# A change to a kernel

A Trainium2 kernel in raw Bass. Each change is traced through the code before it is run; then its result is given, and at the end why.

## The inputs

From the reference program:

~~~python
D_MODEL = 1024
BATCH = 1
SEQ = 256
DEPTH = 2
NORM_EPS = 1e-6
D_FF = 2816
FFN_RES_SCALE = 0.5
CONV_K = 4
SSD_HEADS = 16
SSD_HEAD_DIM = 64
SSD_WIDTH = SSD_HEADS * SSD_HEAD_DIM
SSD_GROUPS = 2
SSD_STATE = 128
SSD_CHUNK = 128
SSD_XBC = SSD_WIDTH + 2 * SSD_GROUPS * SSD_STATE
LRU_WIDTH = 1024
LRU_BLOCKS = 16
LRU_BLOCK_DIM = LRU_WIDTH // LRU_BLOCKS
LRU_C = 8.0
HYB_IN = SSD_WIDTH + SSD_XBC + SSD_HEADS + LRU_WIDTH + LRU_WIDTH
HYB_SPLITS = (SSD_WIDTH,
              SSD_WIDTH + SSD_XBC,
              SSD_WIDTH + SSD_XBC + SSD_HEADS,
              SSD_WIDTH + SSD_XBC + SSD_HEADS + LRU_WIDTH)
HYB_OUT = SSD_WIDTH + LRU_WIDTH
DIFF_HEADS = 8
DIFF_HEAD_DIM = 64
DIFF_WIDTH = DIFF_HEADS * 2 * DIFF_HEAD_DIM
Q_BLOCK = 128
ROPE_THETA = 500000.0
ROT_DIM = DIFF_HEAD_DIM // 4
N_EVEN = (DEPTH + 1) // 2
N_ODD = DEPTH // 2
kernel_name = "hybrid_ssd_rglru_diffattn_macaron"
~~~

The reference program's inputs, by name, type and shape:

~~~text
x: float32 [1, 256, 1024]
norm_ff1: float32 [2, 1024]
ffn1_gate: float32 [2, 1024, 2816]
ffn1_up: float32 [2, 1024, 2816]
ffn1_down: float32 [2, 2816, 1024]
norm_mix: float32 [2, 1024]
norm_ff2: float32 [2, 1024]
ffn2_gate: float32 [2, 1024, 2816]
ffn2_up: float32 [2, 1024, 2816]
ffn2_down: float32 [2, 2816, 1024]
hyb_w_in: float32 [1, 1024, 4624]
ssd_conv_w: float32 [1, 4, 1536]
ssd_conv_b: float32 [1, 1536]
ssd_dt_bias: float32 [1, 16]
ssd_a_log: float32 [1, 16]
ssd_d: float32 [1, 16]
ssd_norm: float32 [1, 1024]
lru_conv_w: float32 [1, 4, 1024]
lru_conv_b: float32 [1, 1024]
lru_w_ra: float32 [1, 16, 64, 64]
lru_b_ra: float32 [1, 1024]
lru_w_ix: float32 [1, 16, 64, 64]
lru_b_ix: float32 [1, 1024]
lru_lambda: float32 [1, 1024]
hyb_w_out: float32 [1, 2048, 1024]
dif_w_qkv: float32 [1, 1024, 3072]
dif_lq1: float32 [1, 64]
dif_lk1: float32 [1, 64]
dif_lq2: float32 [1, 64]
dif_lk2: float32 [1, 64]
dif_subln: float32 [1, 128]
dif_w_o: float32 [1, 1024, 1024]
final_norm: float32 [1024]
~~~

## The kernel

This version passes the check below. Parts that the changes do not touch are left out, as marked.

~~~python
import math
from contextlib import ExitStack
import numpy as np
import concourse.bass as bass
from concourse import mybir
P = 128
D, T, FF = 1024, 256, 2816
DT, FT = D // P, FF // P
TC = T // P
F32, F32R, BF16 = mybir.dt.float32, mybir.dt.float32r, mybir.dt.bfloat16
ALU, ACT, AX = mybir.AluOpType, mybir.ActivationFunctionType, mybir.AxisListType.X
EPS = 1e-6
RING = 4
WARM = 11
KD = FT // 2
SLOT = KD * P
XBC, LW = 1536, 1024
NX, NL = XBC // P, LW // P
HEADS, HD = 16, 64
AH = 8
# ... lines 21 to 28 left out
for _name, _n in (("norm_ff1", 16), ("norm_mix", 16), ("norm_ff2", 16), ("final_norm", 8), ("ssd_conv_w", 4 * NX),
                  ("ssd_conv_b", NX), ("lru_conv_w", 4 * NL), ("lru_conv_b", NL), ("lru_b_ra", NL), ("lru_b_ix", NL),
                  ("lru_lambda", NL), ("ssd_norm", 8), ("ssd_d", 8), ("dif_subln", 1)):
# ... lines 32 to 35 left out
for _name, _n in (("ones", P), ("ident", P), ("tri", P), ("neg", P), ("rot", P), ("cos", T), ("sin", T)):
# ... lines 37 to 39 left out
def norm_weight(phases, n):
    if n == len(phases):
        return VEC["final_norm"]
    kind, i = phases[n]
    if kind == "ffn":
        return VEC["norm_ff1" if i % 2 == 0 else "norm_ff2"] + DT * (i // 2)
    return VEC["norm_mix"] + DT * (0 if kind == "hyb" else 1)
def trunk(nc, a, out, phases=PHASES):
    ctx = ExitStack()
    with ctx:
        def sb(name, shape, dt=F32):
            return ctx.enter_context(nc.sbuf_tensor(name, shape, dt))
        def sem(name):
            return ctx.enter_context(nc.semaphore(name))
        raw = sb("raw", [P, RING, SLOT])
        whi = sb("whi", [P, RING, SLOT], F32R)
        wlo = sb("wlo", [P, RING, SLOT], F32R)
        h = sb("h", [P, DT, T])
        xn = sb("xn", [P, DT, 2, T], F32R)
        hid = sb("hid", [P, FT, 2, T], F32R)
        rb = sb("rb", [P, T])
        rms = sb("rms", [P, T])
        sq = sb("sq", [P, T])
        sumsq = sb("sumsq", [P, T])
        vec = sb("vec", [P, NVEC])
        con = sb("con", [P, NCON])
        eps = sb("eps", [P, 1])
# ... lines 67 to 72 stand in the diff
        def cst(name):
            lo_, hi_ = CON[name]
            return con[:, lo_:hi_]
        ones = cst("ones")
        s_vec = sem("s_vec")
        s_ones = sem("s_ones")
        s_const = sem("s_const")
        s_x = [sem(f"s_x{i}") for i in range(4)]
        s_eps = sem("s_eps")
        s_raw = [sem(f"s_raw{i}") for i in range(RING)]
        s_whi = sem("s_whi")
        s_wlo = sem("s_wlo")
        s_blk = sem("s_blk")
        s_h = sem("s_h")
        s_hr = sem("s_hr")
# ... lines 88 to 109 left out
        for kind, _ in phases:
            first.append(first[-1] + PAIRS[kind])
        def hidden_before(n):
            return FT * sum(1 for kind, _ in phases[:n] if kind == "ffn")
# ... lines 114 to 118 left out
        rb2 = rb[:].unsqueeze(1).to_broadcast([P, 2, T])
        def tile_of(buf, s, k):
            return buf[:, s, 0:k * P].rearrange("p (k m) -> p k m", k=k)
        def load(sp, b, s, src, k, ring_full=True):
            if ring_full and not (isinstance(b, int) and b < RING):
                sp.wait_ge(s_wlo, b - RING + 1)
            sp.dma_start(tile_of(raw, s, k), src).then_inc(s_raw[s], 16)
        def load_x(sp, i):
            tiles = slice(2 * i, 2 * i + 2)
            sp.dma_start(h[:, tiles, :], a["xT"].rearrange("(d p) t -> p d t", p=P)[:, tiles, :]).then_inc(s_x[i], 16)
# ... lines 129 to 186 left out
        def read_out(eng, pair):
# ... lines 188 to 190 left out
            kind, j = phases[n][0], pair - first[n]
            inner = {"ffn": FT, "hyb": 18, "att": 12}[kind]
            if j >= inner:
                eng.wait_ge(s_h, DT * n + (j - inner + 1) * (2 if kind == "att" else 1))
            elif kind == "ffn":
                eng.wait_ge(s_gu, hidden_before(n) + j + 1)
            else:
                eng.wait_ge(s_pr if kind == "hyb" else s_qkv, j + 1)
# ... lines 199 to 222 left out
        def input_sums(dve):
            dve.wait_ge(s_xsq, DT // 2)
            dve.tensor_tensor(xsq[:, 0:4, :], xsq[:, 0:4, :], xsq[:, 4:8, :], ALU.add).then_inc(s_xadd, 1)
            dve.wait_ge(s_xadd, 1)
            dve.tensor_tensor(xsq[:, 0:2, :], xsq[:, 0:2, :], xsq[:, 2:4, :], ALU.add).then_inc(s_xadd, 1)
            dve.wait_ge(s_xadd, 2)
            dve.tensor_tensor(sumsq[:], xsq[:, 0, :], xsq[:, 1, :], ALU.add).then_inc(s_xadd, 1)
        def squares_before(n):
            return n - 1
        def residual_square(pool, n, d):
# ... lines 233 to 242 left out
            pool.tensor_tensor(sumsq[:], sumsq[:], sq[:], ALU.add).then_inc(s_acc, 1)
# ... lines 244 to 261 left out
        def token_rms(act, n):
# ... lines 263 to 265 left out
            act.activation(rms[:], sums_bank(n), ACT.Sqrt, scale=1.0 / D, bias=eps[:, 0:1]).then_inc(s_rms, 1)
# ... lines 267 to 270 left out
        def add_residual(dve, n, d, acc, scale):
            dve.wait_ge(s_acc, DT * squares_before(n) + d + 1)
            dve.scalar_tensor_tensor(h[:, d, :], acc, scale, h[:, d, :], ALU.mult, ALU.add).then_inc(s_h, 1)
# ... lines 274 to 276 left out
        def ffn_sync(sp, n, i):
            gate, up, down = ffn_matrices(i)
            b0 = 2 * first[n]
            def gate_up(it, ring_full):
                for s in range(RING):
                    c = it * (2 * P) + (s // 2) * P
                    load(sp, it * RING + (b0 + s), s,
                         (gate, up)[s % 2][:, bass.ds(c, P)].rearrange("(k p) m -> p k m", p=P), DT, ring_full)
            if n == 0:
                gate_up(0, False)
                sp.dma_start(con[:, 0:P], a["con"][:, 0:P]).then_inc(s_ones, 16)
                gate_up(1, True)
                sp.dma_start(con[:, P:NCON], a["con"][:, P:NCON]).then_inc(s_const, 16)
                sp.dma_start(heads[:], a["heads"]).then_inc(s_const, 16)
            with sp.Fori(2 if n == 0 else 0, FT // 2) as it:
                gate_up(it, True)
            with sp.Fori(0, DT // 2) as it:
                for s in range(RING):
                    rows = down[(s % 2) * KD * P:(s % 2 + 1) * KD * P, :]
                    load(sp, it * RING + (b0 + 2 * FT + s), s,
                         rows[:, bass.ds(it * (2 * P) + (s // 2) * P, P)].rearrange("(k p) m -> p k m", p=P), KD)
        def ffn_tensor(pe, n, i):
# ... lines 299 to 304 left out
            def down(p, g, need=None):
                for m in range(2):
                    multiply_wide(pe, p * 2 + m, 2 * g + m, KD, hid, m * KD, wide(0, g), start=m == 0, stop=m == 1,
# ... lines 308 to 324 left out
        def ffn_scalar(act, n, i, before):
# ... lines 326 to 332 left out
            def hidden_hi(q, g, j):
                act.wait_ge(s_hu, q + 1)
                act.activation(hid[:, bass.ds(j, 1), 0, :].rearrange("p a t -> p (a t)"), hu[:, g, :],
# ... lines 336 to 366 left out
        def ffn_vector(dve, n, i, before):
            p0, hb = first[n], hidden_before(n)
            def merge(p, q, g, early=False):
# ... lines 370 to 373 left out
                dve.tensor_tensor(gu[:, g, :, :], wide_parts(g)[0], cor[:, g, :, :], ALU.add).then_inc(s_gu, 1)
# ... lines 375 to 381 left out
            def hidden_lo(q, g, j):
                dve.wait_ge(s_hhi, q + 1)
                v = hid[:, bass.ds(j, 1), :, :].rearrange("p a b t -> p (a b) t")
# ... lines 385 to 421 left out
        def down_out(dve, n, d):
# ... lines 423 to 427 left out
            dve.scalar_tensor_tensor(h[:, d, :], acc[:, T:2 * T], 0.5, h[:, d, :], ALU.mult, ALU.add).then_inc(s_hr, 1)
            dve.wait_ge(s_hr, hidden_before(n) // FT * DT + d + 1)
            dve.scalar_tensor_tensor(h[:, d, :], acc[:, 0:T], 0.5, h[:, d, :], ALU.mult, ALU.add).then_inc(s_h, 1)
# ... lines 431 to 433 left out
        s_wdt = sem("s_wdt")
        s_pr = sem("s_pr")
        s_cv = sem("s_cv")
        s_tap = sem("s_tap")
        s_xc = sem("s_xc")
        s_dtp = sem("s_dtp")
        s_spx = sem("s_spx")
        s_spe = sem("s_spe")
        s_spu = sem("s_spu")
        s_spl = sem("s_spl")
        s_sp = sem("s_sp")
        s_cs = sem("s_cs")
        s_tokp = sem("s_tokp")
        s_tok = sem("s_tok")
        s_cbp = sem("s_cbp")
# ... lines 449 to 456 stand in the diff
        s_yr = sem("s_yr")
        s_sz = sem("s_sz")
        s_yg = sem("s_yg")
        s_ysq = sem("s_ysq")
        s_ysum = sem("s_ysum")
        s_yrms = sem("s_yrms")
        s_yrb = sem("s_yrb")
        s_ybc = sem("s_ybc")
        s_yn = sem("s_yn")
        s_gp = sem("s_gp")
        s_gs = sem("s_gs")
        s_ix = sem("s_ix")
        s_at = sem("s_at")
        s_v = sem("s_v")
        s_mu = sem("s_mu")
# ... lines 472 to 477 left out
        s_blo = sem("s_blo")
        def grid(at, n, width=T):
            return arena[:, at:at + n * width].rearrange("p (n t) -> p n t", n=n)
        xbc = grid(0, NX)
        xtok = grid(3072, TC, LW)
        sz = grid(5120, NL)
        lh = grid(7168, NL)
        lrw = arena[:, 7168:9216].rearrange("p (t g m) -> p t g m", t=NL, g=2)
        lx_hi = grid(9216, 4)
        lr, li, la = grid(10240, 4), grid(11264, 4), grid(12288, 4)
        pad = arena[:, 13312:13312 + 4 * (T + 3)].rearrange("p (b m t) -> p b m t", b=2, m=2)
        cbm = grid(14348, 2, 3 * P)
        seg = grid(15116, 2, 3 * P)
        seg_z = grid(6400, 2, 3 * P)
# ... lines 492 to 497 stand in the diff
        lam8 = small[:, 80:88]
        lt = [small[:, 88 + 8 * k:96 + 8 * k] for k in range(6)]
        arms = small[:, 136:138]
        yrms = small[:, 150:154].rearrange("p (g c) -> p g c", g=2)
        yrb = small[:, 154:158].rearrange("p (g c) -> p g c", g=2)
        ident, tri = cst("ident"), cst("tri")
        def seg_of(hd):
            m = hd // 2
            return (seg if m % 2 == 0 else seg_z if m < 4 else seg_p)[:, hd % 2, :]
        def gate_of(k):
            return xbc[:, 8 + 2 * k:10 + 2 * k, :] if k < 2 else sz[:, 2 * k - 4:2 * k - 2, :]
        def lx(t):
            return xbc[:, 8 + t, :] if t < 4 else lx_hi[:, t - 4, :]
        CONV = [8, 9, 10, 11, 0, 1, 2, 3, 4, 5, 6, 7]
        ROUNDED_BY_VECTOR = (15, 16)
        OUT_BLOCKS = [(0, 0), (1, 0), (0, 1), (1, 1)] + [(d, q) for d in range(2, DT) for q in range(2)]
        def column(name, c):
            return vec[:, VEC[name] + c:VEC[name] + c + 1]
        CB_BANK = (6, 2)
        def conv_tile(ct):
            if ct < NX:
                return xbc[:, CONV[ct], :], "ssd_conv", NX, CONV[ct]
            return lx(ct - NX), "lru_conv", NL, ct - NX
        def hyb_weights(pool):
            pool.memset(arena[:, 7168:9216], 0.0).then_inc(s_zero, 1)
            pool.wait_ge(s_zero, 1)
            for g, name in enumerate(("lru_w_ra", "lru_w_ix")):
                w = a[name][0].rearrange("(t q) i j -> q i t j", q=2)
                for q in range(2):
                    pool.dma_start(lrw[64 * q:64 * q + 64, :, g, 64 * q:64 * q + 64], w[q]).then_inc(s_hw, 16)
            pool.dma_start(wdt, a["hyb_w_in"][0][:, COL_DT:COL_DT + HEADS].rearrange("(k p) m -> p k m", p=P)
                           ).then_inc(s_hw, 16)
        def hyb_sync(sp, n, i):
            b = 2 * first[n]
# ... lines 532 to 538 stand in the diff
                load(sp, b, b % RING, w_out[q * LW:(q + 1) * LW, d * P:(d + 1) * P]
                     .rearrange("(k p) m -> p k m", p=P), DT)
                b += 1
        def hyb_tensor(pe, n, i):
            p0 = first[n]
            def dt_product():
                pe.wait_ge(s_wdt, 1)
                for k in range(DT):
                    mm = pe.matmul(banks[3][0:HEADS, 0:T], wdt[:, k, :], h[:, k, :], start=k == 0, stop=k == DT - 1)
                mm.then_inc(s_dtp, 1)
            def rows_to_tokens():
                pe.wait_ge(s_cs, 1)
                for k, r in enumerate((DTR[:, 0:P], DTR[:, P:T], NCS[:, 0:P], NCS[:, P:T], ECS[:, 0:P])):
                    mm = pe.transpose(banks[3][:, 16 * k:16 * k + 16], r, ident[0:HEADS, 0:HEADS])
                mm.then_inc(s_tokp, 1)
            def c_dot_b():
                pe.wait_ge(s_xc, 4)
                pe.wait_ge(s_rms, n + 1)
                for g in range(2):
                    bm, cm, out_ = xbc[:, 8 + g, :], xbc[:, 10 + g, :], banks[CB_BANK[g]]
                    pe.matmul(out_[:, 0:T], bm[:, 0:P], cm, start=True, stop=True)
                    pe.matmul(out_[:, T:T + P], bm[:, P:T], cm[:, P:T], start=True, stop=True).then_inc(s_cbp, 1)
            def x_to_tokens(g):
                pe.wait_ge(s_xc, 6 + 2 * g)
                if g >= 2:
                    pe.wait_ge(s_xt, g - 1)
                elif g == 1:
                    pe.wait_ge(s_cb, 2)
                for c in range(TC):
                    for m in range(2):
# ... lines 569 to 579 stand in the diff
                pe.wait_ge(s_xt, t // 2 + 1)
                if t and q == 0:
                    pe.wait_ge(s_yr, t)
                o = banks[6][64 * q:64 * q + 64, :]
                v = seg_of(hd)
                pe.matmul(o[:, 0:T], xtok[:, 0, HD * hd:HD * hd + HD], v[:, 0:T], start=True, stop=False)
                pe.matmul(o[:, P:T], xtok[:, 1, HD * hd:HD * hd + HD], v[:, T:3 * P], start=False,
                          stop=True).then_inc(s_y, 1)
            def lru_gates(t):
                if t == 0:
                    pe.wait_ge(s_hw, 80)
                pe.wait_ge(s_tap, 3 * (NX + t - t % 2) + 5 + t % 2)
                if t == 0:
                    pe.wait_ge(s_xt, 4)
                if t >= 2:
                    pe.wait_ge(s_gs, 2 * (t - 1))
                o = banks[3 + t % 2]
                pe.matmul(o[:, 0:T], lrw[:, t, 0, :], lx(t), start=True, stop=True)
                pe.matmul(o[:, T:2 * T], lrw[:, t, 1, :], lx(t), start=True, stop=True).then_inc(s_gp, 1)
            def group_sums(g):
                pe.wait_ge(s_ysq, 2 * g + 2)
                if g:
                    pe.wait_ge(s_gs, 2 * NL)
                for c in range(TC):
                    for k in range(4):
                        mm = pe.matmul(banks[2 + g][:, T + c:T + c + 1],
                                       sz[:, 4 * g + k, c * P:(c + 1) * P], ones[:, 0:1], start=k == 0, stop=k == 3)
                mm.then_inc(s_ysum, 1)
            def group_scale(g):
                pe.wait_ge(s_yrb, g + 1)
                if g:
                    pe.wait_ge(s_yn, 4)
                for c in range(TC):
                    mm = pe.matmul(banks[2][:, c * P:(c + 1) * P], yrb[:, g, c:c + 1].to_broadcast([P, P]), ident,
                                   start=True, stop=True)
                mm.then_inc(s_ybc, 1)
            after = {s: [] for s in range(18)}
            after[0] += [dt_product]
            after[5] += [c_dot_b]
            after[6] += [rows_to_tokens]
# ... lines 620 to 626 stand in the diff
            after[14] += [lambda: group_sums(0)]
            after[16] += [lambda: group_scale(0)]
            after[16] += [lambda: group_sums(1)]
            after[17] += [lambda: group_scale(1)]
            for j in range(18):
                read_out(pe, p0 + j - 2)
                for m in range(2):
                    b = 2 * (p0 + j) + m
                    multiply(pe, b, b % RING, DT, xn, 0, half(p0 + j, m),
                             need=(lambda t: pe.wait_ge(s_xlo, DT * n + t + 1)) if j + m == 0 else None)
                if j == 0:
                    token_sums(pe, n)
                for task in after[j]:
                    task()
            def ready(t):
                pe.wait_ge(s_ylo if t < 8 else s_blo, t % 8 + 1)
            for k, (d, q) in enumerate(OUT_BLOCKS):
# ... lines 644 to 646 left out
                multiply(pe, b, b % RING, DT, hid, 8 * q, half(p0 + 18 + d, 0), start=q == 0, stop=q == 1,
                         need=ready if d == 0 else None)
        def hyb_scalar(act, n, i, before):
            p0 = first[n]
            def conv_first(j):
                act.wait_ge(s_pr, j + 1)
                for m in range(2):
                    o, name, _, c = conv_tile(2 * j + m)
                    k3 = (NX if name == "ssd_conv" else NL) * 3
                    act.activation(o, pad[:, j % 2, m, 3:3 + T], ACT.Identity, scale=column(name + "_w", k3 + c),
                                   bias=column(name + "_b", c)).then_inc(s_cv, 1)
            def conv_silu(j):
                for m in range(2):
                    act.wait_ge(s_tap, 6 * j + 5 + m)
                    o = conv_tile(2 * j + m)[0]
                    act.activation(o, o, ACT.Silu).then_inc(s_xc, 1)
            def softplus_exp():
                act.wait_ge(s_spx, 2)
                act.activation(E_, X_, ACT.Abs).then_inc(s_spe, 1)
                act.activation(lt[1], lt[0], ACT.Abs).then_inc(s_spe, 1)
                act.wait_ge(s_spe, 2)
                act.activation(E_, E_, ACT.Exp, scale=-1.0).then_inc(s_spe, 1)
                act.activation(lt[1], lt[1], ACT.Exp, scale=-1.0).then_inc(s_spe, 1)
                act.activation(arms[0:HEADS, 0:1], heads[:, 1:2], ACT.Exp).then_inc(s_spe, 1)
            def softplus_ln():
                act.wait_ge(s_spu, 2)
# ... lines 673 to 680 stand in the diff
                    act.wait_ge(s_hl, 4)
                o = banks[3 + t % 2]
                act.activation(lr[:, t % 4, :], o[:, 0:T], ACT.Sigmoid, bias=column("lru_b_ra", t)).then_inc(s_gs, 1)
                act.activation(li[:, t % 4, :], o[:, T:2 * T], ACT.Sigmoid,
                               bias=column("lru_b_ix", t)).then_inc(s_gs, 1)
            def decays_of_lru(k):
                act.wait_ge(s_gs, 8 * k + 8)
                for t in range(4 * k, 4 * k + 4):
                    act.activation(la[:, t % 4, :], lr[:, t % 4, :], ACT.Exp, scale=nlam8[:, t:t + 1]).then_inc(s_at, 1)
                act.wait_ge(s_at, 8 * k + 4)
                for t in range(4 * k, 4 * k + 4):
                    act.activation(lr[:, t % 4, :], lr[:, t % 4, :], ACT.Tanh, scale=lam8[:, t:t + 1]).then_inc(s_at, 1)
            def mult_of_lru(k):
                act.wait_ge(s_v, 3 * k + 2)
                act.activation(lr[:, :, :], lr[:, :, :], ACT.Sqrt, scale=SQRT_UP).then_inc(s_mu, 1)
# ... lines 696 to 701 left out
                v = gate_of(k)
                act.activation(v, v, ACT.Gelu_apprx_tanh).then_inc(s_gl, 1)
            def lru_hi(k):
                act.wait_ge(s_yb, k + 1)
                for m in range(2):
                    act.activation(hid[:, 8 + 2 * k + m, 0, :], gate_of(k)[:, m, :], ACT.Copy).then_inc(s_bhi, 1)
            def group_rms(g):
                act.wait_ge(s_ysum, g + 1)
                act.activation(yrms[:, g, :], banks[2 + g][:, T:T + TC], ACT.Sqrt, scale=1.0 / 512,
                               bias=eps[:, 0:1]).then_inc(s_yrms, 1)
            def y_hi(t):
                act.wait_ge(s_yn, t + 1)
                act.activation(hid[:, t, 0, :], xbc[:, t, :], ACT.Copy).then_inc(s_yhi, 1)
            todo = {s: [] for s in range(20)}
            for j in range(6):
# ... lines 717 to 723 stand in the diff
            todo[2] += [softplus_exp]
            todo[3] += [softplus_ln]
            for k, s in enumerate((11, 12, 15)):
                todo[s] += [lambda k=k: gates(2 * k), lambda k=k: gates(2 * k + 1)]
            todo[12] += [lambda: decays_of_lru(0)]
            todo[13] += [lambda: silu_z(0)]
            todo[14] += [lambda: mult_of_lru(0)]
            todo[16] += [lambda: decays_of_lru(1)]
            todo[17] += [lambda: gelu(0), lambda: group_rms(0)]
            todo[18] += [lambda: group_rms(1), lambda: mult_of_lru(1), lambda: gelu(1)]
            todo[18] += [lambda: lru_hi(0)] + [lambda t=t: y_hi(t) for t in range(4)]
            todo[19] += [lambda t=t: y_hi(t) for t in range(4, 8)]
            todo[19] += [lambda: lru_hi(1), lambda: gelu(2), lambda: gelu(3)]
            for s in range(20):
# ... lines 738 to 753 left out
        def hyb_vector(dve, n, i, before):
# ... lines 755 to 763 left out
            def conv_taps(j):
                for k in (2, 1, 0):
                    for m in range(2):
# ... lines 767 to 771 left out
                        else:
                            dve.wait_ge(s_tap, 6 * j + 2 * (2 - k) + m - 1)
                        dve.scalar_tensor_tensor(o, pad[:, j % 2, m, k:k + T], column(name + "_w", k * step + c), o,
                                                 ALU.mult, ALU.add).then_inc(s_tap, 1)
            def dt_weights():
                dve.wait_ge(s_hw, 80)
                w = norm_weight(phases, n)
                dve.tensor_tensor(wdt, wdt, vec[:, w:w + DT].unsqueeze(2).to_broadcast([P, DT, HEADS]),
                                  ALU.mult).then_inc(s_wdt, 1)
                dve.memset(pad[:, :, :, 0:3], 0.0).then_inc(s_wdt, 1)
            def softplus_args():
                dve.wait_ge(s_dtp, 1)
                link(dve.tensor_tensor(X_, banks[3][0:HEADS, 0:T], rb[0:HEADS, :], ALU.mult))
                dve.tensor_scalar(X_, X_, heads[:, 0:1], None, ALU.add).then_inc(s_spx, 1)
                dve.tensor_scalar(lt[0], vec[:, VEC["lru_lambda"]:VEC["lru_lambda"] + NL], -1.0, None,
                                  ALU.mult).then_inc(s_spx, 1)
            def softplus_u():
                dve.wait_ge(s_spe, 5)
                dve.tensor_scalar(U_, E_, 1.0, None, ALU.add).then_inc(s_spu, 1)
                dve.tensor_scalar(lt[2], lt[1], 1.0, None, ALU.add).then_inc(s_spu, 1)
                dve.wait_ge(s_spu, 2)
            def softplus_ratio(u, d, m):
                link(dve.tensor_scalar(d, u, -1.0, None, ALU.add))
                link(dve.tensor_scalar(m, d, 0.0, None, ALU.is_equal))
                link(dve.tensor_tensor(d, d, m, ALU.add))
                link(dve.reciprocal(d, d))
            def softplus_end(x, e, l, d, m, out_):
                link(dve.tensor_tensor(l, l, m, ALU.add))
                link(dve.tensor_tensor(e, e, d, ALU.mult))
                link(dve.tensor_tensor(l, l, e, ALU.mult))
                link(dve.scalar_tensor_tensor(out_, x, 0.0, l, ALU.max, ALU.add))
            def steps_of_dt():
                dve.wait_ge(s_spl, 2)
                softplus_end(X_, E_, L_, D_, M_, DTR)
                link(dve.tensor_scalar(DTA, DTR, arms[0:HEADS, 0:1], -1.0, ALU.mult, ALU.mult))
# ... lines 807 to 811 left out
            def sums_of_dt():
                for c in range(TC):
                    link(dve.tensor_tensor_scan(cs[:, c * P:(c + 1) * P], ones[0:HEADS, :], DTA[:, c * P:(c + 1) * P],
                                                0.0, ALU.mult, ALU.add))
                link(dve.tensor_scalar(NCS, cs, -1.0, None, ALU.mult))
                dve.tensor_scalar(ECS[:, 0:P], cs[:, 0:P], -1.0, cs[:, P - 1:P], ALU.mult, ALU.add).then_inc(s_cs, 1)
            def take_tok():
                dve.wait_ge(s_tokp, 1)
                dve.tensor_copy(tok, banks[3][:, 0:80]).then_inc(s_tok, 1)
                dve.wait_ge(s_tok, 1)
            def take_cb(g):
                dve.wait_ge(s_cbp, g + 1)
                for c in (0, 2):
                    link(dve.tensor_tensor(cbm[:, g, c * P:(c + 1) * P], banks[CB_BANK[g]][:, c * P:(c + 1) * P], tri,
                                           ALU.mult))
                dve.tensor_copy(cbm[:, g, P:T], banks[CB_BANK[g]][:, P:T]).then_inc(s_cb, 1)
            def take_x(g):
                dve.wait_ge(s_xtp, g + 1)
                src = banks[(4, 2)[g % 2]][:, :].rearrange("p (c q e) -> p c q e", c=TC, q=4)
# ... lines 831 to 847 stand in the diff
                                         ALU.add).then_inc(s_yr, 1)
            def lru_mult2(k):
                dve.wait_ge(s_at, 8 * k + 8)
                dve.wait_ge(s_ix, k + 1)
                t = lxb(k)
                dve.tensor_tensor(t, la[:, :, :], la[:, :, :], ALU.mult).then_inc(s_v, 1)
                dve.wait_ge(s_v, 3 * k + 1)
                dve.scalar_tensor_tensor(lr[:, :, :], t, 1.0, lr[:, :, :], ALU.add, ALU.mult).then_inc(s_v, 1)
            def lru_scan(k):
                dve.wait_ge(s_mu, k + 1)
                dve.scalar_tensor_tensor(li[:, :, :], lr[:, :, :], SQRT_UP ** -0.5, li[:, :, :], ALU.mult,
                                         ALU.mult).then_inc(s_v, 1)
                dve.wait_ge(s_v, 3 * k + 3)
                for t in range(4 * k, 4 * k + 4):
                    dve.tensor_tensor_scan(lh[:, t, :], la[:, t % 4, :], li[:, t % 4, :], 0.0, ALU.mult,
                                           ALU.add).then_inc(s_hl, 1)
# ... lines 864 to 872 left out
            def lru_lo(k):
                dve.wait_ge(s_yb, k + 1)
                for m in range(2):
                    dve.wait_ge(s_bhi, 2 * k + m + 1)
                    t = 8 + 2 * k + m
                    dve.tensor_tensor(hid[:, t, 1, :], gate_of(k)[:, m, :], hid[:, t, 0, :].bitcast(F32),
# ... lines 879 to 883 left out
                dve.wait_ge(s_ybc, g + 1)
                dve.wait_ge(s_yg, 2 * g + 2)
                for t in range(4 * g, 4 * g + 4):
                    dve.scalar_tensor_tensor(xbc[:, t, :], xbc[:, t, :], column("ssd_norm", t), banks[2][:, 0:T],
                                             ALU.mult, ALU.mult).then_inc(s_yn, 1)
            def y_lo(t):
                dve.wait_ge(s_yn, t + 1)
                dve.wait_ge(s_yhi, t + 1)
                dve.tensor_tensor(hid[:, t, 1, :], xbc[:, t, :], hid[:, t, 0, :].bitcast(F32),
                                  ALU.subtract).then_inc(s_ylo, 1)
            todo = {s: [] for s in range(20)}
            todo[0] += [dt_weights]
            todo[2] += [softplus_args]
            todo[3] += [softplus_u]
            todo[4] += [lambda: softplus_ratio(U_, D_, M_)]
            todo[5] += [steps_of_dt]
            todo[6] += [sums_of_dt]
            todo[7] += [lambda: take_cb(0), lambda: take_cb(1)]
            todo[8] += [take_tok]
            for g, s in enumerate((8, 9, 9, 10)):
                todo[s] += [lambda g=g: take_x(g)]
# ... lines 905 to 911 stand in the diff
            todo[18] += [lambda: lru_lo(0)] + [lambda t=t: y_lo(t) for t in range(4)]
            todo[19] += [lambda: lru_lo(1)]
            for j in range(10):
                todo[j + 2] += [lambda j=j: conv_taps(j)]
            todo[7] += [scale_of_lambda]
            def read_pair(j):
                if j < 10:
                    scaled(j, pad[:, j % 2, :, 3:3 + T])
                elif j < 14:
                    scaled(j, sz[:, 2 * (j - 10):2 * (j - 10) + 2, :])
                else:
                    gate_scaled(j - 14)
            for s in range(20):
                if s < 2:
# ... lines 926 to 931 stand in the diff
                        y_lo(t)
                convert_lo(dve, p0 + s, DT, s in ROUNDED_BY_VECTOR)
                if s == 1:
                    token_scale(dve, n)
                for task in todo[s]:
                    task()
            for k in (2, 3):
                lru_out(k)
            for k in (2, 3):
                lru_lo(k)
            def out_tile(d, between=lambda: None):
                p = p0 + 18 + d
                dve.wait_ge(s_blk, 2 * (p0 + 18) + OUT_BLOCKS.index((d, 1)) + 1)
                add_residual(dve, n, d, half(p, 0), 1.0)
                between()
                residual_lo(dve, n + 1, d)
            for s in range(20, 26):
                out_tile(s - 20, lambda: convert_lo(dve, p0 + s, DT))
            return [lambda: out_tile(DT - 2), lambda: out_tile(DT - 1)]
# ... lines 951 to 961 stand in the diff
            def gate_y(k):
                pool.wait_ge(s_sz, k // 2 + 1)
                pool.wait_ge(s_yr, 2 * k + 2)
                y, z = xbc[:, 2 * k:2 * k + 2, :], sz[:, 2 * k:2 * k + 2, :]
# ... lines 966 to 979 stand in the diff
        s_lam = sem("s_lam")
        s_lamp = sem("s_lamp")
        s_lame = sem("s_lame")
        s_mask = sem("s_mask")
        s_qkv = sem("s_qkv")
        s_rot = sem("s_rot")
        s_t1 = sem("s_t1")
        s_t2 = sem("s_t2")
        s_qr = sem("s_qr")
        s_sc = sem("s_sc")
        s_mx = sem("s_mx")
        s_nm = sem("s_nm")
        s_exp = sem("s_exp")
        s_at1 = sem("s_at1")
# ... lines 994 to 1007 left out
        for name, size in (("qk", 4 * T), ("t1", 2 * T), ("t2", 2 * T), ("qr", 4 * T), ("pr", 4 * W3), ("aa", 2 * W3),
                           ("tmp", W3), ("ats", AH * W3), ("vf", 4 * T), ("vt", TC * D), ("on", 4 * T), ("squares", 4 * T)):
# ... lines 1010 to 1019 left out
        vt = places["vt"].rearrange("p (c e) -> p c e", c=TC)
# ... lines 1021 to 1035 left out
        def att_sync(sp, n, i):
            b = 2 * first[n]
            w, wo = a["dif_w_qkv"][0], a["dif_w_o"][0]
            cols = [c for t in range(AH) for c in (P * t, D + P * t)]
            cols = [2 * D + P * t for t in range(4)] + cols + [2 * D + P * t for t in range(4, AH)]
            for c in cols:
                load(sp, b, b % RING, w[:, c:c + P].rearrange("(k p) m -> p k m", p=P), DT)
                b += 1
            for d in range(DT):
                load(sp, b, b % RING, wo[:, d * P:(d + 1) * P].rearrange("(k p) m -> p k m", p=P), DT)
                b += 1
        def att_tensor(pe, n, i):
# ... lines 1048 to 1057 left out
            def scores(t):
# ... lines 1059 to 1065 left out
                for rows, cols, at_, to in ((0, P, 0, P), (P, T, P, W3)):
                    for c in range(2):
                        q, k = (qr[64 * c:64 * c + 64, t % 2, g, :] for g in range(2))
                        mm = pe.matmul(banks[5 + c][:, at_:to], q[:, rows:rows + P], k[:, 0:cols], start=False,
                                       stop=to == W3)
                mm.then_inc(s_sc, 1)
            def weights_turned(t):
# ... lines 1073 to 1075 left out
                for k in range(3):
                    mm = pe.transpose(banks[7][:, k * P:k * P + P], aa[:, t % 2, k * P:k * P + P], ident)
                mm.then_inc(s_tr, 1)
            def v_turned(i):
# ... lines 1080 to 1086 left out
                for c in range(TC):
                    for m in range(2):
                        mm = pe.transpose(banks[3 + i // 2][:, (2 * c + m) * P:(2 * c + m + 1) * P],
                                          vf[:, i % 2, m * T + c * P:m * T + c * P + P], ident)
                mm.then_inc(s_vtp, 1)
            def outputs(i):
# ... lines 1093 to 1100 left out
                for m in range(2):
                    t = 2 * i + m
                    o = banks[O_BANK[i]][:, m * T:(m + 1) * T]
                    v0, v1 = (vt[:, c, t * P:t * P + P] for c in range(TC))
# ... lines 1105 to 1108 left out
            def outputs_turned(i):
# ... lines 1110 to 1114 left out
                for k in range(4):
                    mm = pe.transpose(banks[OT_BANK[i]][:, k * P:(k + 1) * P], on[:, i % 2, k, :], ident)
                mm.then_inc(s_ot, 1)
            after = {s: [] for s in range(12)}
            after[0] += [lambda_sums]
            for t in range(AH):
                if t < 6:
                    after[t + 6] += [lambda t=t: weights_turned(t)]
            for t in range(AH):
                after[t + 4] += [lambda t=t: scores(t)]
            for t in range(AH):
                after[t + 3] += [lambda t=t: turn(t)]
            after[1] += [lambda: v_turned(0)]
            after[2] += [lambda: v_turned(1)]
            after[8] += [lambda: outputs(0)]
            after[10] += [lambda: outputs(1), lambda: outputs_turned(0)]
            after[11] += [lambda: v_turned(2), lambda: outputs_turned(1)]
            for j in range(12):
# ... lines 1133 to 1139 left out
                for task in after[j]:
                    task()
            def out_block(k, part=None):
# ... lines 1143 to 1148 left out
                multiply(pe, b, b % RING, DT, hid, 0, out_acc(n, k),
# ... lines 1150 to 1166 left out
        def att_scalar(act, n, i, before):
            p0 = first[n]
            def lambda_exp():
                act.wait_ge(s_lamp, 1)
                act.activation(lexp, banks[3][:, 0:2], ACT.Exp).then_inc(s_lame, 1)
            def exponentials(t):
                act.wait_ge(s_nm, t + 1)
                for qb, (lo, hi) in enumerate(QB):
                    for c in range(2):
                        k = 2 * qb + c
                        act.activation(pr[:, t % 2, c, lo:hi], banks[5 + c][:, lo:hi], ACT.Exp, scale=0.125,
                                       bias=nm[:, t % 2, k:k + 1], accum_out=sm[:, t % 2, k:k + 1]).then_inc(s_exp, 1)
# ... lines 1179 to 1181 left out
            def take_v(i):
                act.wait_ge(s_vtp, i + 1)
                act.activation(vt[:, :, i * T:(i + 1) * T], banks[3 + i // 2][:, :].rearrange("p (c e) -> p c e", c=TC),
                               ACT.Copy).then_inc(s_vt, 1)
            def output_rms(i):
# ... lines 1187 to 1193 left out
                act.activation(orms[:, i % 2, :], oss[:, i % 2, :], ACT.Sqrt, scale=1.0 / P,
                               bias=eps[:, 0:1]).then_inc(s_orms, 1)
            def output_hi(i):
                act.wait_ge(s_ot, i + 1)
                act.activation(hid[:, 2 * i:2 * i + 2, 0, :], banks[OT_BANK[i]][:, :].rearrange("p (m t) -> p m t", m=2),
# ... lines 1199 to 1231 left out
        def att_vector(dve, n, i, before):
            p0 = first[n]
            def lambda_products():
                dve.wait_ge(s_lamin, 16)
                dve.tensor_tensor(lprod, lamin[:, 0:2], lamin[:, 2:4], ALU.mult).then_inc(s_lam, 1)
                dve.tensor_copy(maskb[:, 0:P], ident).then_inc(s_mask, 1)
# ... lines 1238 to 1240 left out
            def lambda_value():
# ... lines 1242 to 1244 left out
                dve.tensor_scalar(lam, lam, LAMBDA_INIT, None, ALU.add).then_inc(s_lam, 1)
# ... lines 1246 to 1256 left out
            def rope(t):
                dve.wait_ge(s_rot, t + 1)
                dve.tensor_tensor(t2, banks[4][:, :].rearrange("p (g t) -> p g t", g=2),
                                  cst("sin").unsqueeze(1).to_broadcast([P, 2, T]), ALU.mult).then_inc(s_t2, 1)
# ... lines 1261 to 1264 left out
                dve.tensor_tensor(qr[:, t % 2, :, :], t1, t2, ALU.add).then_inc(s_qr, 1)
            def maxima(t):
                dve.wait_ge(s_sc, t + 1)
                for qb, (lo, hi) in enumerate(QB):
# ... lines 1269 to 1272 left out
            def head_weights(t):
# ... lines 1274 to 1284 left out
                for qb, (lo, hi) in enumerate(QB):
# ... lines 1286 to 1292 left out
            def output_norm(i):
# ... lines 1294 to 1298 left out
                dve.tensor_tensor(on[:, i % 2, :, :], banks[O_BANK[i]][:, :].rearrange("p (k e) -> p k e", k=4),
                                  orb[:, i % 2, :].unsqueeze(2).to_broadcast([P, 4, P]), ALU.mult).then_inc(s_on, 1)
            def output_lo(i):
                dve.wait_ge(s_ohi, i + 1)
                dve.scalar_tensor_tensor(hid[:, 2 * i:2 * i + 2, 1, :],
                                         banks[OT_BANK[i]][:, :].rearrange("p (m t) -> p m t", m=2), wsub,
                                         hid[:, 2 * i:2 * i + 2, 0, :].bitcast(F32), ALU.mult,
# ... lines 1306 to 1348 left out
        def att_gpsimd(pool, n):
            for t in range(AH):
# ... lines 1351 to 1353 left out
                pool.tensor_tensor(t1, qk[:, t % 2, :, :], cst("cos").unsqueeze(1).to_broadcast([P, 2, T]),
# ... lines 1355 to 1358 left out
        def _(sp):
            load_x(sp, 0)
            sp.dma_start(vec[:], a["vec"]).then_inc(s_vec, 16)
            for i in range(1, DT // 2):
                load_x(sp, i)
            for n, (kind, i) in enumerate(phases):
                {"ffn": ffn_sync, "hyb": hyb_sync, "att": att_sync}[kind](sp, n, i)
            for d in range(0, DT, 2):
                sp.wait_ge(s_fin, d // 2 + 1)
                sp.dma_start(out.rearrange("(d p) t -> p d t", p=P)[:, d:d + 2, :], fin[:, d:d + 2, :]
                             ).then_inc(s_out, 16)
            sp.wait_ge(s_out, 16 * DT // 2)
        @block.tensor
        def _(pe):
# ... lines 1373 to 1375 left out
            for n, (kind, i) in enumerate(phases):
                {"ffn": ffn_tensor, "hyb": hyb_tensor, "att": att_tensor}[kind](pe, n, i)
            token_sums(pe, last)
        @block.scalar
        def _(act):
# ... lines 1381 to 1384 left out
            for n, (kind, i) in enumerate(phases):
                before = {"ffn": ffn_scalar, "hyb": hyb_scalar, "att": att_scalar}[kind](act, n, i, before)
# ... lines 1387 to 1390 left out
        def _(dve):
# ... lines 1392 to 1395 left out
            for n, (kind, i) in enumerate(phases):
                before = {"ffn": ffn_vector, "hyb": hyb_vector, "att": att_vector}[kind](dve, n, i, before)
# ... lines 1398 to 1404 left out
        def _(pool):
            for n in range(len(phases) + 1):
                for d in range(DT) if n else ():
                    residual_square(pool, n, d)
                if n == 0:
                    pool.wait_ge(s_gu, 4)
                    if any(kind == "hyb" for kind, _ in phases):
# ... lines 1412 to 1417 left out
def tables():
# ... lines 1419 to 1421 left out
    put("ident", np.eye(P))
# ... lines 1423 to 1425 left out
    hd, rot = 64, 16
# ... lines 1427 to 1431 left out
    for c in range(P // hd):
        for r in range(half):
            lo, hi = c * hd + r, c * hd + half + r
# ... lines 1435 to 1441 left out
def kernel(**inputs):
# ... lines 1443 to 1449 left out
    rows = [x[k].reshape(-1, P) for k in order]
    rows += [_np.repeat(x["ssd_d"].reshape(-1), HD).reshape(-1, P), x["dif_subln"].reshape(-1, P)]
    arrays = {
        "xT": _np.ascontiguousarray(x["x"][0].T),
        "vec": _np.ascontiguousarray(_np.concatenate(rows, axis=0).T),
# ... lines 1455 to 1461 left out
    args = {k: nc.dram_tensor(f"in_{k}", v.shape, _mybir.dt.from_np(v.dtype), kind="ExternalInput").ap()
            for k, v in arrays.items()}
    out = nc.dram_tensor("out_h", (D, T), _mybir.dt.float32, kind="ExternalOutput").ap()
# ... lines 1465 to 1467 left out
~~~

## The check

Each version is built for the chip and then run in the instruction-level simulator with its race detector on. The run must end, and the outputs must be finite and agree with the reference within bounds. A version can fail by a data race, a semaphore race, a deadlock, NaN or inf, wrong values, a read of memory that it has not written, or a refusal by the build. The simulator fills memory that was never written with NaN and refuses most reads of bytes that still belong to an earlier tile.

## Change 1, to the kernel above

~~~diff
--- before.py
+++ after.py
@@ -67,6 +67,7 @@
         arena = sb("arena", [P, 16272])
         small = sb("small", [P, 160])
         heads = sb("heads", [HEADS, 3])
+        cs_rows = nc.dram_tensor("cs_rows", (HEADS, T), F32, kind="Internal").ap()
         psum = ctx.enter_context(nc.psum_tensor("psum", [P, 8, 512], F32))
         banks = [psum[:, i, :] for i in range(8)]
         scores_ps = psum[:, 5:7, :]
@@ -449,8 +450,8 @@
         s_cb = sem("s_cb")
         s_xtp = sem("s_xtp")
         s_xt = sem("s_xt")
-        s_csb = sem("s_csb")
-        s_seg = sem("s_seg")
+        s_csd = sem("s_csd")
+        s_csb = [sem(f"s_csb{i}") for i in range(4)]
         s_dec = sem("s_dec")
         s_m = sem("s_m")
         s_y = sem("s_y")
@@ -492,6 +493,7 @@
         seg_p = grid(13312, 2, 3 * P)
         wdt = arena[:, 15884:16012].rearrange("p (k m) -> p k m", k=DT)
         cs = arena[0:HEADS, 16012:16268]
+        csb = hid[:, 0:8, :, :].rearrange("p a b t -> p (a b) t").bitcast(F32)
         row = [arena[0:HEADS, 9216 + T * k:9216 + T * (k + 1)] for k in range(16)]
         X_, E_, U_, L_, D_, M_, DTR, DTA, NCS, ECS = row[:10]
         tok = small[:, 0:80]
@@ -532,7 +534,15 @@
             w_in, w_out = a["hyb_w_in"][0], a["hyb_w_out"][0]
             cols = [COL_XBC + P * t for t in CONV] + [COL_XB + P * t for t in range(NL)]
             cols += [COL_Z + P * t for t in range(NL)] + [COL_GATE + P * t for t in range(NL)]
-            for c in cols:
+            for j, c in enumerate(cols):
+                if j == 18:
+                    sp.wait_ge(s_cs, 1)
+                    sp.dma_start(cs_rows[:, :], cs).then_inc(s_csd, 16)
+                    sp.wait_ge(s_csd, 16)
+                if j in (18, 20, 22, 24):
+                    q = (j - 18) // 2
+                    rows = cs_rows[4 * q:4 * q + 4, :].unsqueeze(0).to_broadcast([P, 4, T])
+                    sp.dma_start(csb[:, 4 * q:4 * q + 4, :], rows).then_inc(s_csb[q], 16)
                 load(sp, b, b % RING, w_in[:, c:c + P].rearrange("(k p) m -> p k m", p=P), DT)
                 b += 1
             for d, q in OUT_BLOCKS:
@@ -569,11 +579,6 @@
                         mm = pe.transpose(banks[(4, 2)[g % 2]][:, (2 * c + m) * P:(2 * c + m + 1) * P],
                                           xbc[:, 2 * g + m, c * P:(c + 1) * P], ident)
                 mm.then_inc(s_xtp, 1)
-            def broadcast_cs(hd):
-                if hd >= 2:
-                    pe.wait_ge(s_seg, hd - 1)
-                pe.matmul(banks[5 + 2 * (hd % 2)][:, 0:T], ident[0:HEADS, hd:hd + 1].to_broadcast([HEADS, P]), cs,
-                          start=True, stop=True).then_inc(s_csb, 1)
             def head_y(hd):
                 t, q = hd // 2, hd % 2
                 pe.wait_ge(s_m, hd + 1)
@@ -620,7 +625,6 @@
             for g, s in enumerate((6, 7, 7, 8)):
                 after[s] += [lambda g=g: x_to_tokens(g)]
             for m in range(8):
-                after[6 + m] += [lambda m=m: broadcast_cs(2 * m), lambda m=m: broadcast_cs(2 * m + 1)]
                 after[8 + m] += [lambda m=m: head_y(2 * m), lambda m=m: head_y(2 * m + 1)]
             for k, s in enumerate((9, 10, 13, 14)):
                 after[s] += [lambda k=k: lru_gates(2 * k), lambda k=k: lru_gates(2 * k + 1)]
@@ -673,8 +677,16 @@
                 act.activation(L_, U_, ACT.Ln).then_inc(s_spl, 1)
                 act.activation(lt[3], lt[2], ACT.Ln).then_inc(s_spl, 1)
             def decay(hd):
-                act.wait_ge(s_seg, hd + 1)
-                act.activation(seg_of(hd), seg_of(hd), ACT.Exp).then_inc(s_dec, 1)
+                act.wait_ge(s_csb[hd // 4], 16)
+                act.wait_ge(s_tok, 1)
+                if hd >= 4:
+                    act.wait_ge(s_y, hd - 3)
+                if hd == 8:
+                    act.wait_ge(s_tap, 3 * (NX + NL))
+                c, v = csb[:, hd, :], seg_of(hd)
+                act.activation(v[:, 0:P], c[:, 0:P], ACT.Exp, bias=tok[:, 32 + hd:33 + hd])
+                act.activation(v[:, P:T], c[:, P:T], ACT.Exp, bias=tok[:, 64 + hd:65 + hd])
+                act.activation(v[:, T:3 * P], c[:, P:T], ACT.Exp, bias=tok[:, 48 + hd:49 + hd]).then_inc(s_dec, 1)
             def gates(t):
                 act.wait_ge(s_gp, t + 1)
                 if t == 4:
@@ -717,7 +729,7 @@
                 todo[j + 3] += [lambda j=j: conv_silu(j)]
             todo[16] += [lambda: gates(6), lambda: gates(7)]
             for m in range(8):
-                todo[9 + m] += [lambda m=m: decay(2 * m), lambda m=m: decay(2 * m + 1)]
+                todo[8 + m] += [lambda m=m: decay(2 * m), lambda m=m: decay(2 * m + 1)]
             todo[15] += [lambda: silu_z(1)]
             for j in range(10):
                 todo[j + 2] += [lambda j=j: conv_first(j)]
@@ -831,17 +843,10 @@
                 dts = tok[:, 0:32].rearrange("p (c q) -> p c q", c=TC)[:, :, 4 * g:4 * g + 4]
                 dst = xtok[:, :, 4 * g * HD:(4 * g + 4) * HD].rearrange("p c (q e) -> p c q e", q=4)
                 dve.tensor_tensor(dst, src, dts.unsqueeze(3).to_broadcast([P, TC, 4, HD]), ALU.mult).then_inc(s_xt, 1)
-            def exponents(hd):
-                dve.wait_ge(s_csb, hd + 1)
-                if hd >= 4:
-                    dve.wait_ge(s_y, hd - 3)
-                if hd == 8:
-                    dve.wait_ge(s_tap, 3 * (NX + NL))
-                c, v = banks[5 + 2 * (hd % 2)], seg_of(hd)
-                dve.tensor_scalar(v[:, 0:P], c[:, 0:P], tok[:, 32 + hd:33 + hd], 0.0, ALU.add, ALU.min)
-                dve.tensor_scalar(v[:, P:T], c[:, P:T], tok[:, 64 + hd:65 + hd], None, ALU.add)
-                dve.tensor_scalar(v[:, T:3 * P], c[:, P:T], tok[:, 48 + hd:49 + hd], 0.0, ALU.add,
-                                  ALU.min).then_inc(s_seg, 1)
+            def head_m(hd):
+                dve.wait_ge(s_dec, hd + 1)
+                v = seg_of(hd)
+                dve.scalar_tensor_tensor(v, v, 1.0, cbm[:, hd // 8, :], ALU.min, ALU.mult).then_inc(s_m, 1)
             def take_y(t):
                 dve.wait_ge(s_y, 2 * t + 2)
                 dve.scalar_tensor_tensor(xbc[:, t, :], xbc[:, t, :], column("ssd_d", t), banks[6][:, 0:T], ALU.mult,
@@ -905,7 +910,6 @@
             todo[15] += [lambda: lru_scan(0)]
             for m in range(8):
                 todo[10 + m] += [lambda m=m: take_y(m)]
-                todo[8 + m] += [lambda m=m: exponents(2 * m), lambda m=m: exponents(2 * m + 1)]
             todo[13] += [lambda: lru_mult2(0)]
             todo[17] += [lambda: lru_mult2(1), lambda: lru_out(0), lambda: y_rrms(0)]
             todo[18] += [lambda: y_norm(0), lambda: y_rrms(1), lambda: lru_scan(1), lambda: lru_out(1)]
@@ -926,6 +930,9 @@
                     before[s]()
                 if s >= 2:
                     read_pair(s - 2)
+                if 9 <= s < 17:
+                    head_m(2 * s - 18)
+                    head_m(2 * s - 17)
                 if s == 19:
                     y_norm(1)
                     for t in range(4, 8):
@@ -951,11 +958,6 @@
         def lxb(k):
             return xbc[:, 8:12, :] if k == 0 else lx_hi[:, :, :]
         def hyb_gpsimd(pool, n):
-            def head_m(hd):
-                pool.wait_ge(s_dec, hd + 1)
-                if hd == 0:
-                    pool.wait_ge(s_cb, 2)
-                pool.tensor_tensor(seg_of(hd), seg_of(hd), cbm[:, hd // 8, :], ALU.mult).then_inc(s_m, 1)
             def lru_ix(k):
                 pool.wait_ge(s_gs, 8 * k + 8)
                 pool.tensor_tensor(li[:, :, :], li[:, :, :], lxb(k), ALU.mult).then_inc(s_ix, 1)
@@ -966,14 +968,9 @@
                 pool.tensor_tensor(y, y, z, ALU.mult).then_inc(s_yg, 1)
                 pool.wait_ge(s_yg, k + 1)
                 pool.tensor_tensor(z, y, y, ALU.mult).then_inc(s_ysq, 1)
-            for m in range(8):
-                head_m(2 * m)
-                head_m(2 * m + 1)
-                if m == 3:
-                    lru_ix(0)
-                if m in (5, 6):
-                    gate_y(m - 5)
-            gate_y(2)
+            lru_ix(0)
+            for k in range(3):
+                gate_y(k)
             lru_ix(1)
             gate_y(3)
         s_lamin = sem("s_lamin")
~~~

### Trace

1. The hunks in order.
 - New DRAM tensor `cs_rows` (16, 256).
 - Semaphores: `s_csb` becomes four, `s_csd` is new, `s_seg` goes.
 - `csb` is an F32 view of `hid[:, 0:8, :, :]`, [128, 16, 256].
 - SP: before column 18, wait for `s_cs`, store `cs`, wait for `s_csd`. Before columns 18, 20, 22 and 24, broadcast four rows.
 - PE: `broadcast_cs` (banks 5 and 7) goes.
 - ACT: `decay` makes three Exp from `csb` with bias from `tok`, in `todo[8+m]` instead of 9+m.
 - DVE: `exponents` goes; `head_m` arrives at s = 9..16 with min 1.0 and then mult.
 - Pool: `head_m` goes; `lru_ix` and `gate_y` remain.

2. Shapes. `hid[:, 0:8]` is 8*2 = 16 rows of 256, so `csb[:, hd, :]` is in range for hd 15. The source `[P, 4, T]` matches `csb[:, 4*q:4*q+4, :]` for q = 0..3, ending at row 16. A repeated source is allowed in a DMA, and dim 0 of the destination is the partitions. Both sides are 4-byte. Descriptors stay near 512 rows over 16 engines, far below 65,535.

3. Is `cs` complete when SP stores it? `s_cs` is raised by the ECS operation, after the linked scans and the linked NCS. The store covers `arena[0:HEADS, 16012:16268]`. DMAs on one queue are not ordered, as the Trainium skill says in "DMA: Bandwidth & Descriptors". Here `sp.wait_ge(s_csd, 16)` waits for the full count before any row is read back.

4. Does the broadcast overwrite live `hid`? The previous FFN's down product reads `hid` on PE. DVE reads those results before its s = 6, and `s_cs` comes from `todo[6]`. The ACT and DVE writers of `hid` precede those products. The next writers are `y_hi(t)` and `y_lo(t)` at 18 and 19. `y_hi` waits for `s_yn`, which DVE raises after it has waited for every `s_dec`, so it follows every `decay` (last in `todo[15]`), and ACT itself has waited for all four `s_csb`. `y_lo` waits for `s_yhi`. `lru_hi` writes rows 8 and up of `hid`, outside the view.

5. Operands of `decay`. Each quarter has its own semaphore, hd//4 = 0..3, with one increment of 16 each. `tok` is written by `take_tok`, and `act.wait_ge(s_tok, 1)` follows it. Offsets 32, 64 and 48 carry over from the removed code: NCS chunk 0, ECS, NCS chunk 1. The three Exp write disjoint columns and only the last raises `s_dec`; ScalarE is a strict FIFO per the Trainium skill's "TensorE: Matmul & The Clock Gate".

6. Reuse of segments. Head 4 reuses head 0's row: s_y >= 1 is `head_y(0)`. Head 15 needs 12, which is `head_y(11)`. Head 8 waits for `s_tap` 60, so `pad` is finished on DVE before `seg_p` (first used by head 10) lands at 13312. ACT's own last pad read, `conv_first(9)`, is in `todo[11]`, and the `s_tap` wait of `decay(8)` in 12 covers it too, since `conv_taps` waited for its `s_cv`.
 `seg_z` spans 6400..7168 and overlaps sz tiles 5..7. `read_pair(12)` writes tiles 4 and 5 at DVE s = 14, after `take_y(3)` in `todo[13]` waited for s_y 8. That covers heads 6 and 7.

7. `head_m` lost `pool.wait_ge(s_cb, 2)`. Does DVE read `cbm` on its own queue without a wait? `take_cb` runs in `todo[7]`. `take_tok` in `todo[8]` issues later and DVE then waits for its completion, `dve.wait_ge(s_tok, 1)`; VectorE is FIFO. `head_m(0)` is at s = 9, and s_dec itself follows s_tok. The read of `v` waits for `s_dec, hd + 1`. Both `v` and `cbm` slices are [128, 384] in SBUF, starting at partition 0, so they are legal.

8. SP cycle? Column 17 needs s_wlo for local blocks 0..13, converted by DVE s = 6 before its tasks. The store of `cs` before column 18 then waits only for DVE `todo[6]`, which needs no later column. Quarter 1 sits after columns 18 and 19 (pair 7 converted), and head 4 is in ACT `todo[10]`. Quarter 3 needs pair 9, and head 12 is in ACT 14. None depends on its own consumer.

9. Engine cycle, first trip: ACT `todo[8]` needs `take_tok`, first in DVE `todo[8]`. DVE s = 9 needs decay 0 and 1. PE `after[8]` needs s_m 2 from that. ACT 10 needs s_y 1.
 Middle, t = 4: PE `after[12]` needs s_m 9 and s_yr 4, from DVE s = 13 and `todo[13]`. Those need ACT `todo[12]`, whose decay 8 and 9 want s_y 6, done in `after[10]`.
 Last: decay 14 and 15 in ACT 15 want s_y 12 from `after[13]`; DVE s = 16 follows, then `after[15]`. In `todo[15]` the decays stand before `silu_z(1)` and `gates(4)`, so nothing loops back.

10. Pool without `head_m`. `lru_ix(0)` waits for s_gs 8. Its `li` comes from ACT gates, and `lxb(0)` was complete before PE's gate products through `s_tap`. `lru_mult2(0)` waits for `s_ix`. `gate_y(k)` keeps `s_sz` and `s_yr`. `gate_y(2)` touches sz 4 and 5, already clear by step 6. `lru_ix(1)` needs s_gs 16 from ACT 16, and `gate_y(3)` needs s_yr 8 from DVE 17; no earlier Pool work is held that they need.

11. Removed PE and DVE waits. Bank 6 moves from C·B to y: s_m 1 follows `take_cb`. Bank 2 keeps `s_cb, 2`. Banks 3 and 4 keep `s_xt, 4`, which also follows `take_tok`. Banks 5 and 7 only lose a user. `conv_first(6)` overwrites xbc 8 and 9; its s_pr 7 comes at DVE s = 8, after `take_cb`.

12. Values. Previously exp(min(x, 0)); now min(exp(x), 1), which is equal for every x. On the masked side of the diagonal x = cs_l - cs_s is positive, and beyond about 88 Exp gives inf. `ALU.min` with 1.0 comes before the mask product, so inf * 0 cannot form. Could inf still arise on the way? The size of dt*A over 128 steps depends on inputs that are not printed, so this stays open. In the middle part both terms are at most 0, up to rounding, so the cap changes nothing.

13. Weighing. Orders, aliases and cycles close. The riskiest new access is the broadcast into `hid`, closed by `sp.wait_ge(s_cs, 1)` before it and `act.wait_ge(s_csb[hd // 4], 16)` after it. The remaining doubt is a transient inf in the unclamped Exp, if the decay is steep and the check looks at intermediates. The forecast is a pass.

Verdict before the run: it passes the check (chance of passing: 70 in 100).

### Result

The version produced NaN or inf.

~~~text
NonfiniteError: dt.float32@hid_set:[[11264, 128], [1, 128]]_acted has 8128 nonfinite elements, 49.609375%
~~~

## Trying a fix

Step 12 left this open. `hid_set`, row stride 11264 = 22·2·256, is `csb`, read by a 128-column `Exp` in `decay`; 8128 = 128·127/2 is the masked triangle, where x > 0 overflows before `head_m` applies `ALU.min`. The argument must be bounded from above before both triangular `Exp`s.

~~~diff
--- before.py
+++ after.py
@@ -452,4 +452,5 @@
         s_xt = sem("s_xt")
         s_csd = sem("s_csd")
+        s_seg = sem("s_seg")
         s_csb = [sem(f"s_csb{i}") for i in range(4)]
         s_dec = sem("s_dec")
@@ -685,7 +686,10 @@
                     act.wait_ge(s_tap, 3 * (NX + NL))
                 c, v = csb[:, hd, :], seg_of(hd)
-                act.activation(v[:, 0:P], c[:, 0:P], ACT.Exp, bias=tok[:, 32 + hd:33 + hd])
+                act.activation(v[:, 0:P], c[:, 0:P], ACT.Abs, bias=tok[:, 32 + hd:33 + hd]).then_inc(s_seg, 1)
+                act.activation(v[:, T:3 * P], c[:, P:T], ACT.Abs, bias=tok[:, 48 + hd:49 + hd]).then_inc(s_seg, 1)
+                act.wait_ge(s_seg, 2 * hd + 2)
+                act.activation(v[:, 0:P], v[:, 0:P], ACT.Exp, scale=-1.0)
                 act.activation(v[:, P:T], c[:, P:T], ACT.Exp, bias=tok[:, 64 + hd:65 + hd])
-                act.activation(v[:, T:3 * P], c[:, P:T], ACT.Exp, bias=tok[:, 48 + hd:49 + hd]).then_inc(s_dec, 1)
+                act.activation(v[:, T:3 * P], v[:, T:3 * P], ACT.Exp, scale=-1.0).then_inc(s_dec, 1)
             def gates(t):
                 act.wait_ge(s_gp, t + 1)
~~~

On kept entries x is at most 0, so exp(-|x|) equals exp(x); on masked ones it is finite, at most 1, and `cbm` makes it zero. The middle block has no positive x beyond rounding. `s_seg` rises twice per head, and ScalarE waits for 2·hd + 2 before reading in place, so no engine cycle is added. The remaining risk is a later fault, such as a race over `hid` or the segments, that the first stop hid. Chance of passing: 82 in 100.

The patched version passed the check.

The run confirms that bounding both triangular arguments removes the nonfinite results; it was not run on a chip. This is a cure: those blocks now give at most 1 on every entry. It keeps the DMA broadcast and the move of the products to VectorE. It adds two activations and a wait inside ScalarE per head, and leaves `ALU.min` with 1.0 redundant there. The argument of the middle block stays unclamped, since it is not positive beyond rounding.

## Why change 1 failed

The deciding rule comes from the message, which reports a single activation's nonfinite result; the stated check says only "NaN or inf". Before the change, `exponents` applied `0.0, ALU.add, ALU.min` ahead of Exp on exactly the two diagonal blocks.

On a chip the failing code would likely clamp inf to 1 before the mask product and give right values. That was not run.

The trace in hindsight. Step 12 reached the place and let it go: "beyond about 88 Exp gives inf", then "this stays open". Step 13 left it as a "remaining doubt". The check lists "NaN or inf" as a failure without limiting it to the outputs. The removed clamp stood on the blocks where masked arguments are positive, and `cs` sums up to 128 steps of dt*A. That deserved a forecast of NaN or inf.

The patch also shows where a wait inside one engine is needed. The Trainium skill warns in "VectorE: DVE Perf Modes" that in-order issue does not make a same-engine read-after-write safe, so the patched `decay` waits on `s_seg` between each Abs and the Exp that reads its result.

To carry over. When a clamp moves from before an Exp to after it, bound the unclamped argument over the masked entries too. If it can pass about 88, forecast a nonfinite intermediate under a check that inspects each result, even where a later min restores the value.
